# Model trunk with recurrent branches and a Strassen-form two-layer MLP

A Trainium2 kernel in Tile, and a series of changes to it. Each change is traced through the code, then its result is given.

The kernel runs a trunk over 2048 prompt and 32 sample columns: projections, gated recurrent and S5 branches, a norm, and then a two-layer MLP on three column groups. For each of 16 hidden chunks `mlp1` forms seven block products, and `mlp2_seven` takes up to four chunks at a time and adds seven more products into `acc`; the last two chunks of group 2 go through `weights2` and `mlp2_plain` instead. `split` turns every MLP operand into a float32r half and its remainder, and each product is three matmuls over those halves per contraction block. Raw weights rotate over tags `l` and `t` by `RAWS`, split operands over `h` and `s` by `SLOTS`, and weight loads follow each other on the `SP` queue through `last_w`. Tracked tile accesses order the engines and DMAs, and a tile gets its slot only when the earlier holder's readers are done.

## The inputs

The reference program's inputs, by name, type and shape:

~~~text
x_prompt: float32 [1, 2048, 1024]
x_sample: float32 [8, 4, 1024]
state_conv: float32 [1, 8, 3, 512]
state_rglru_h: float32 [1, 8, 512]
state_s5_re: float32 [1, 8, 32, 64]
state_s5_im: float32 [1, 8, 32, 64]
c_prompt: float32 [1, 1024]
c_sample: float32 [8, 1024]
ada_w: float32 [1, 1024, 6144]
ada_b: float32 [1, 6144]
in_proj: float32 [1, 1024, 1536]
conv_w: float32 [1, 4, 512]
conv_b: float32 [1, 512]
rg_wr: float32 [1, 8, 64, 64]
rg_br: float32 [1, 8, 64]
rg_wi: float32 [1, 8, 64, 64]
rg_bi: float32 [1, 8, 64]
rg_lam: float32 [1, 512]
s5_a_re: float32 [1, 32, 64]
s5_a_im: float32 [1, 32, 64]
s5_log_dt: float32 [1, 32]
s5_b_re: float32 [1, 32, 64, 16]
s5_b_im: float32 [1, 32, 64, 16]
s5_c_re: float32 [1, 32, 16, 64]
s5_c_im: float32 [1, 32, 16, 64]
s5_d: float32 [1, 32, 16]
glu_w: float32 [1, 512, 512]
glu_b: float32 [1, 512]
out_proj: float32 [1, 1024, 1024]
ln1_g: float32 [1, 1024]
ln1_b: float32 [1, 1024]
mlp_w1: float32 [1, 1024, 4096]
mlp_b1: float32 [1, 4096]
mlp_w2: float32 [1, 4096, 1024]
mlp_b2: float32 [1, 1024]
ln2_g: float32 [1, 1024]
ln2_b: float32 [1, 1024]
~~~

## The kernel

This version passes the check below. Parts that the changes do not touch are left out, as marked.

~~~python
import math
from contextlib import ExitStack
import concourse.bass as bass
import concourse.tile as tile
from concourse import mybir
from concourse.masks import make_identity
from concourse._compat import with_exitstack
F32 = mybir.dt.float32
F32R = mybir.dt.float32r
I32 = mybir.dt.int32
AF = mybir.ActivationFunctionType
ALU = mybir.AluOpType
PSUM = bass.MemoryType.PSUM
DRAM = bass.MemoryType.DRAM
P = 128
D = 1024
KD = D // P
TP = 2048
NS, JS = 8, 4
TS = NS * JS
T = TP + TS
FF = 4096
G, NST, KC = 32, 64, 16
L = 8
NCH = TP // L
NC2 = NCH + 2 * NS
ALPHA = 2.0 ** 0.25
EPS = 1e-5
MAGIC = 12582912.0
@with_exitstack
def trunk(ctx: ExitStack, tc: tile.TileContext, *args):
# ... lines 32 to 35 left out
    V, S, Q, PE, SP = nc.vector, nc.scalar, nc.gpsimd, nc.tensor, nc.sync
    def tt(eng, out, in0, in1, op):
        return eng.tensor_tensor(out=out, in0=in0, in1=in1, op=op)
    def mul(eng, out, x, y):
        return tt(eng, out, x, y, ALU.mult)
    def add(eng, out, x, y):
        return tt(eng, out, x, y, ALU.add)
    def sub(eng, out, x, y):
        return tt(eng, out, x, y, ALU.subtract)
    def ts(eng, out, in0, s1, s2=None, op0=ALU.mult, op1=ALU.add):
        if s2 is None:
            eng.tensor_scalar(out, in0, s1, None, op0)
        else:
            eng.tensor_scalar(out, in0, s1, s2, op0, op1)
    def stt(out, in0, s, in1, op0=ALU.mult, op1=ALU.add):
        return V.scalar_tensor_tensor(out, in0, s, in1, op0, op1)
    def act(out, in_, f, **kw):
        return S.activation(out, in_, f, **kw).ins
    def f32(ap):
        return ap.bitcast(F32)
    def after_all(firsts, thens):
        for x in thens:
            for y in firsts:
                tc.add_manual_dep(x, y.name, mybir.DependencyInfo(mybir.DependencyClass.NoSync,
                                                                  mybir.DependencyReason.DATA), reason="table order")
    def split(hi, lo, src, eng):
        act(hi, src, AF.Copy)
        return sub(eng, lo, src, f32(hi))
    cst = ctx.enter_context(tc.tile_pool(name="cst", bufs=1))
    dr = ctx.enter_context(tc.tile_pool(name="dr", bufs=1, space=DRAM))
    def ctile(shape, nm, dt=F32):
        return cst.tile(shape, dt, tag=nm, name=nm)
    def dtile(shape, nm):
        return dr.tile(shape, F32, tag=nm, name=nm)
# ... lines 70 to 73 left out
    Xd = dtile([4, P, T], "Xd")
    Nd = dtile([KD, P, T], "Nd")
    Od = {g: dtile([4, 4, P, 704], f"Od{g}") for g in (1, 2)}
    Cd = dtile([2, 2, KD, P, 348], "Cd")
    BCd = dtile([4, P, 2, 8, P], "BCd")
    Td = dtile([240, 512], "Td")
    ident = ctile([P, P], "ident")
    make_identity(nc, ident)
    rowsA = [("ada_b", 48)]
    rowsB = [("mlp_b1", 32), ("conv_w", 16), ("conv_b", 4), ("rg_br", 4), ("rg_bi", 4), ("rg_lam", 4), ("glu_b", 4),
             ("mlp_b2", 8), ("ln1_g", 8), ("ln1_b", 8)]
    vec = {}
    mods = ctile([P, 48, 9], "mods")
# ... lines 87 to 98 left out
    def rpool(name, bufs=1):
        return tc.tile_pool(name=name, bufs=bufs, side="right", reuse_waits="tile")
    def lpool(name, bufs=1):
        return tc.tile_pool(name=name, bufs=bufs, reuse_waits="tile")
    def bank(name, bufs=1):
        return tc.tile_pool(name=name, bufs=bufs, space=PSUM, reuse_waits="tile")
    psum = ctx.enter_context(bank("ps"))
    def ptile(shape, tag, nm):
        return psum.tile(shape, F32, tag=tag, name=nm, bufs=2)
    rp = ctx.enter_context(lpool("rp"))
    def raw_tile(nm):
        return rp.tile([P, D], F32, tag="raw", name=nm, bufs=3)
# ... lines 111 to 115 left out
    def wslot(nm, which, pool, bufs=5):
        return pool.tile([P, D], F32R, tag="w" + which, name=which + nm, bufs=bufs)
    def wpair(nm, src, eng, pool, view=None, scale=None, after_ins=None, hi_on_v=False):
        raw = stage[0]("r" + nm)
        with tc.issue_after(after_ins) if after_ins is not None else ExitStack():
            last_pair[0] = SP.dma_start(raw if view is None else view(raw), src).ins
        wh, wl = wslot(nm, "h", pool), wslot(nm, "l", pool)
        if scale is None:
            if hi_on_v:
                V.tensor_copy(wh, raw)
                sub(eng, wl, raw, f32(wh))
            else:
                split(wh, wl, raw, eng)
        else:
            ts(V, wh, raw, scale)
            stt(wl, raw, scale, f32(wh), ALU.mult, ALU.subtract)
        return wh, wl
    def by_k(t):
        return t.rearrange("p (k c) -> p k c", k=KD)
    def ada_load(sec, k, t):
        last_pair[0] = SP.dma_start(t, ada_w[k * P:(k + 1) * P, sec * D:(sec + 1) * D]).ins
        return t
    def ada_mm(pa, k, ws):
        for e, w in enumerate(ws):
            for n in range(2):
                q = 64 * n + 32 * e
                PE.matmul(pa[q:q + 32, :], cT[:, k + e, :], w[:, n * 512:n * 512 + 512], start=(k == 0),
                          stop=(k == KD - 2), tile_position=(0, q))
    def ada_fin(pa, sec):
        sb = raw_tile(f"adasb{sec}")[:, 0:512]
        V.tensor_copy(sb, pa)
        pm = ptile([P, 4, 2, 9], "C", f"pm{sec}")
        for k in range(4):
            PE.matmul(pm[:, k, :], sb[:, k * P:k * P + P], sel, start=True, stop=True)
        add(V, mods[:, sec * 8:sec * 8 + 8, :].rearrange("p (n k) s -> p k n s", n=2), pm,
            vec["ada_b"][:, sec * 8:sec * 8 + 8].rearrange("p (n k) -> p k n", n=2).unsqueeze(3).to_broadcast([P, 4, 2, 9]))
    def load_w(m, eng, pool, after_ins=None):
        wh, wl = wpair(f"win{m}", inw[:, m * P:m * P + P].rearrange("(k p) c -> p k c", p=P), eng, pool, by_k,
                       after_ins=after_ins)
        return by_k(wh), by_k(wl)
    RAW_GATE = (6, 7)
    GLU_BANKS, OUT_BANKS = "AB", "DB"
    def small(nm, n=4):
        return ctile([P, n], nm)
# ... lines 160 to 189 left out
    def rg_tile(rg, nm, tag, dt=F32, bufs=1, w=288):
        return rg.tile([P, 4, w], dt, tag=tag, name=nm, bufs=bufs)
    def rg_weights(rg):
        wgh = rg.tile([P, 2, 4, P], F32R, tag="wgh", name="wgh")
        wgl = rg.tile([P, 2, 4, P], F32R, tag="wgl", name="wgl")
        wgr = rg.tile([P, 2, 4, P], F32, tag="xc", name="wgr", bufs=2)
# ... lines 196 to 201 left out
        sct = rg.tile([24, 512], F32, tag="rr", name="sct")
        SP.dma_start(sct, a["state_conv"][0].rearrange("s w f -> (s w) f"))
        sht = rg.tile([8, 512], F32, tag="gi", name="sht")
# ... lines 205 to 209 left out
        xas = rg.tile([P, 4, NS, 7], F32, tag="xas", name="xas")
        V.tensor_copy(xas[:, :, :, 0:3], pst[:, :, 0:24].rearrange("p f (s w) -> p f s w", w=3))
        h0s = rg.tile([P, 4, NS], F32, tag="h0s", name="h0s")
# ... lines 213 to 262 left out
    def rg_scan(rg, pi):
# ... lines 264 to 280 left out
        if last:
            a0 = rr[:, :, npr:n].rearrange("p f (s j) -> p f s j", j=JS)[:, :, :, 0]
            b0 = gi[:, :, npr:n].rearrange("p f (s j) -> p f s j", j=JS)[:, :, :, 0]
            t8 = rg.tile([P, 4, NS], F32, tag="t8", name="t8")
# ... lines 285 to 290 left out
        hp = rg.tile([P, 4], F32, tag="hp", name=f"hp{pi}", bufs=2)
# ... lines 292 to 298 left out
        yh = pool.tile([P, 4, 288], F32R, tag="yah", name=f"yah{pi}")
        yl = pool.tile([P, 4, 288], F32R, tag="yal", name=f"yal{pi}")
        split(yh[:, :, :n], yl[:, :, :n], gt[:, :, :n], Q)
        b["ya"] = (yh, yl)
    with lpool("ab") as ab:
        def halves(nm):
            return [(ab.tile([P, 4, 288], F32R, tag="hh", name=f"{nm}h{q}", bufs=4),
                     ab.tile([P, 4, 288], F32R, tag="hl", name=f"{nm}l{q}", bufs=4)) for q in range(2)]
        def proj(w, hs, nt, nm):
            wh, wl = w
            acc = ptile([P, 288], "A", nm)
            for k in range(KD):
                hh, hl = hs[k // 4]
                kk = k % 4
                PE.matmul(acc[:, :nt], wh[:, k, :], hh[:, kk, :nt], start=(k == 0), stop=False)
                PE.matmul(acc[:, :nt], wh[:, k, :], hl[:, kk, :nt], start=False, stop=False)
                PE.matmul(acc[:, :nt], wl[:, k, :], hh[:, kk, :nt], start=False, stop=(k == KD - 1))
            return acc
        def piece(hb):
            return hb * 256, 256 + (TS if hb == 7 else 0)
        u_out = {}
        WX = V, Q, Q, Q
        XB, WB = 4, 4
        def load_x(hb):
            xst[hb] = []
            for i in range(2):
                x = f32(wslot(f"x{hb}_{i}", "lh"[i], wpb))
                with tc.issue_after(u_out[hb - XB] if hb > 4 else last_pair[0]):
                    last_pair[0] = SP.dma_start(x, xp[hb * 256 + i * P:hb * 256 + i * P + P, :]).ins
                xst[hb].append(x)
        def make_h(hb):
            t0, nt = piece(hb)
            hfs = [ab.tile([P, 4, 288], F32, tag="hf", name=f"hf{hb}_{q}", bufs=2) for q in range(2)]
# ... lines 332 to 375 left out
        BARE = 2
        free = iter(["hh", "hl"] * 4)
        def early_tile(nm):
            return ab.tile([P, 4, 288], F32, tag=next(free), name=nm, bufs=4).rearrange("p f t -> p (f t)")[:, 0:D]
# ... lines 380 to 390 left out
        for nm, rows in (("A", rowsA), ("B", rowsB)):
            n = sum(r for _, r in rows)
            rt = ab.tile([P, 4, 288], F32, tag="hf", name="rt" + nm, bufs=2)[:, 0, 0:P]
# ... lines 394 to 399 left out
        def ada_early(sec, tile_):
            pa = ptile([P, 512], "D", f"pa{sec}")
            for k in range(0, KD, 2):
                ada_mm(pa, k, [ada_load(sec, k + e, tile_(f"ada{sec}_{k + e}")) for e in range(2)])
                for _ in range(2):
                    if vjobs:
                        S.dma_start(*vjobs.pop(0))
            return pa
        def vec_fin(nm):
            rt, rows, n = vec.pop(nm)
            ps = ptile([P, P], "C", "vps" + nm)
            PE.transpose(ps[:, :n], rt[:n, :], ident[:n, :n])
            vt = ctile([P, n], "vec" + nm)
            V.tensor_copy(vt, ps[:, :n])
            o = 0
            for key, r in rows:
                vec[key] = vt[:, o:o + r]
                o += r
# ... lines 418 to 435 left out
        def put_u(hb, m, xb, shift=None):
            ncc = 32 + (16 if hb == 7 else 0)
            if shift is not None:
                ts(V, xb[:, :, 0:32], xb[:, :, 0:32], shift, None, ALU.add)
            u_out[hb] = SP.dma_start(Ud[m, :, :, hb * 32:hb * 32 + ncc].rearrange("j p c -> p j c"), xb[:, :, :ncc]).ins
        for hb in range(8):
# ... lines 442 to 449 left out
            for m in range(4):
# ... lines 451 to 456 left out
                else:
                    xb = ab.tile([P, L, 48], F32, tag="stg", name=f"xb{hb}_{m}", bufs=4)
# ... lines 459 to 469 left out
        def load_h(hb):
            t0, nt = piece(hb)
            hs = halves(f"b{hb}")
            for q in range(2):
                hh, hl = hs[q]
                hf = ab.tile([P, 4, 288], F32, tag="hf", name=f"hg{hb}_{q}", bufs=2)
# ... lines 476 to 491 left out
        RG_AT = 5
        PAIR_U = [2.0 * i for i in range(16)] + [99]
        for hb in range(8):
# ... lines 495 to 511 left out
            for m in range(8):
# ... lines 513 to 517 left out
                st = ab.tile([P, 384], F32, tag="stg", name=f"st{hb}_{m}", bufs=4)
# ... lines 519 to 532 left out
    AG = ctile([P, KD], "AG")
    AB = ctile([P, KD, 9], "AB")
# ... lines 535 to 545 left out
    def rstd_of(pool, mv, nm, np_):
        r = pool.tile([P, 1], F32, tag="rstd", name=nm, bufs=2)[:np_]
        v = pool.tile([P, 1], F32, tag="rvar", name=nm + "v", bufs=2)[:np_]
        t = pool.tile([P, 1], F32, tag="rtmp", name=nm + "t", bufs=2)[:np_]
        ts(V, v, mv[:, 1:2], EPS, None, ALU.add)
        V.tensor_scalar(t.bitcast(I32), v.bitcast(I32), 1, None, ALU.arith_shift_right)
        V.tensor_scalar(r.bitcast(I32), t.bitcast(I32), -1.0, 1597463007.0, ALU.mult, ALU.add)
        ts(V, v, v, -0.5, None, ALU.mult)
        for _ in range(3):
            stt(t, r, v, r, ALU.mult, ALU.mult)
            stt(r, t, 1.5, r, ALU.add, ALU.mult)
        return r
    HW = 348
# ... lines 559 to 561 left out
    NCK = FF // P // 2
    h2 = {}
    def h2_tile(pool, nm, gidx, n):
        h2[nm] = [pool.tile([P, 4, n * HW], F32R, tag=f"h2{nm}{x}", name=f"h2{nm}{x}{gidx}") for x in "hl"]
# ... lines 566 to 578 left out
    def sums(ra, rb, w):
        a1, a2, b1, b2 = ra[..., :w], ra[..., w:], rb[..., :w], rb[..., w:]
        sub(V, a1, a2, a1)
        sub(V, a2, b2, a2)
        sub(V, b2, b2, a1)
        sub(V, b1, b1, b2)
    def h2_put(nm, kk, o, x, eng):
        n = x.shape[-1]
        ks = kk if isinstance(kk, int) else slice(*kk)
        split(h2[nm][0][:, ks, o:o + n], h2[nm][1][:, ks, o:o + n], x, eng)
    def first_rows(kk, hs, tile_):
        g0, npr, w = groups[0]
        rr = []
        for h in hs:
            r = tile_(f"nf{kk}_{h}_{len(hs)}")[:, :2 * w]
            last_w[0] = SP.dma_start(r, Nd[4 * h + kk, :, g0:g0 + 2 * w]).ins
            affine(r.unsqueeze(1), (4 * h + kk,), 0, len(hs) == 1)
            rr.append(r)
        return rr
    def first_h(tile_):
        w = groups[0][2]
        for nm, n in (("b1", 1), ("t13", 2), ("t42", 2)):
            h2_tile(p5r, nm, 0, n)
        for kk in range(4):
            ra, rb = first_rows(kk, (0, 1), tile_)
            h2_put("b1", kk, 0, ra[:, :w], Q)
            sums(ra, rb, w)
            h2_put("t13", kk, 0, ra, Q)
            h2_put("t42", kk, 0, rb, V)
    def first_b2(tile_):
        h2_tile(p5[0], "b2", 0, 2)
        for kk in range(4):
            rb, = first_rows(kk, (1,), tile_)
            h2_put("b2", kk, 0, rb, V if kk % 2 else Q)
# ... lines 613 to 639 left out
                h2_put(nm, (kk, kk + 2), o, x, CE[gidx - 1][e])
            e += 1
            yield
    CE = (Q, V, Q, Q, Q, V, V), (Q, V, Q, Q, Q, V, V)
    w1, w2 = a["mlp_w1"][0], a["mlp_w2"][0]
    turn4 = {"s": 0, "r": 0}
    SLOTS, RAWS = ["hhhhhs"], ["ltltltltl"]
    def quad(kind, nm):
        pat = (SLOTS if kind == "s" else RAWS)[0]
        x = pat[turn4[kind] % len(pat)]
        turn4[kind] += 1
        t = p5[0].tile([P, D], F32R, tag="slot" + x, name=nm, bufs=1 if x == "s" else 4) if x in "st" else wslot(nm, x, wpa)
        return t if kind == "s" else f32(t)
    def w_load(t, src):
        with ExitStack() as es:
            if last_w[0] is not None:
                es.enter_context(tc.issue_after(last_w[0]))
            last_w[0] = SP.dma_start(t, src).ins
    def operand(nm, v):
        t = quad("s", nm)
        hi, lo = (t[:, 512 * i:512 * i + 512].rearrange("p (a b) -> p a b", a=v.shape[1]) for i in range(2))
        split(hi, lo, v, Q)
        return hi, lo
    def order_of(gidx, c):
        if c:
            return "a11", "a12", "s2", "s1", "s3", "s4", "a22"
        return ("a11", "a12", "s4", "s2", "s1", "s3", "a22") if gidx else ("a11", "s2", "s1", "s3", "a22", "a12", "s4")
    def weights(gidx, c):
        nm = f"{gidx}_{c}"
        r = []
        for h in range(2):
            t = stage[0](f"rw1{h}_{nm}").rearrange("p (k c) -> p k c", k=4)
            w_load(t, w1[512 * h:512 * h + 512, c * 256:c * 256 + 256].rearrange("(k p) c -> p k c", p=P))
            r.append(t)
        a11, a21 = r[0][:, :, 0:P], r[0][:, :, P:2 * P]
        a12, a22 = r[1][:, :, 0:P], r[1][:, :, P:2 * P]
        at = {"a11": a11, "a12": a12, "a22": a22, "s1": a21, "s2": a11, "s3": a21, "s4": a12}
        ops, led = {}, False
        for key in order_of(gidx, c):
            if key[0] == "s" and not led:
                led = True
                add(V, a21, a21, a22)
                sub(V, a11, a21, a11)
            if key == "s3":
                sub(V, a21, a22, a11)
            elif key == "s4":
                sub(V, a12, a12, a11)
            ops[key] = operand(f"w1{key}_{nm}", at[key])
        return ops
    def weights2(gidx, c):
        r = []
        for f in range(2):
            t = stage[0](f"rw2{f}_{gidx}_{c}")
            w_load(t, w2[(2 * c + f) * P:(2 * c + f) * P + P, :])
            r.append(t)
        return [[operand(f"w2{f}{s_}_{gidx}_{c}", r[f][:, 512 * s_:512 * s_ + 512].unsqueeze(1)) for f in range(2)]
                for s_ in range(2)]
    p4_cm = lpool("p4")
    p4 = p4_cm.__enter__()
    turns = {}
    def rot(tags, nm):
        turns[tags] = turns.get(tags, -1) + 1
        return ptile([P, 512], tags[turns[tags] % len(tags)], nm)
# ... lines 703 to 705 left out
    def glu_in(pi):
        last = pi == 7
        npr = 256
        n = npr + (TS if last else 0)
        c0, ncp = pi * 32, 32
        ncc = ncp + (16 if last else 0)
        if pi:
            gy = p4.tile([P, 4, 288], F32, tag="gy", name=f"gy{pi}")
        else:
            gy = raw_tile("gy0").rearrange("p (f t) -> p f t", f=4)
        for f in range(4):
            SP.dma_start(gy[:, f, :npr].rearrange("p (i c) -> p i c", i=L),
                         Yd[f, :, :, c0:c0 + ncp].rearrange("i p c -> p i c"))
        if last:
            Q.tensor_copy(gy[:, :, npr:n], ysm)
        if pi:
            gyh = p4.tile([P, 4, 288], F32R, tag="gyh", name=f"gyh{pi}")
            gyl = p4.tile([P, 4, 288], F32R, tag="gyl", name=f"gyl{pi}")
# ... lines 724 to 729 left out
    for k in range(2):
        wh, wl = wpair(f"glu{k}", a["glu_w"][0][2 * k * P:2 * k * P + 2 * P, :].rearrange("(k p) c -> p k c", p=P), V, wpa,
                       lambda t: t.rearrange("p (k c) -> p k c", k=2))
        gw.append((wh.rearrange("p (k c) -> p k c", k=2), wl.rearrange("p (k c) -> p k c", k=2)))
    hgb = p4.tile([P, 4], F32, tag="hgb", name="hgb")
    ts(V, hgb, vec["glu_b"], 0.5, None, ALU.mult)
# ... lines 736 to 753 left out
    ysm = p4.tile([P, 4, TS], F32, tag="ysm", name="ysm")
# ... lines 755 to 758 left out
    def glu_block(pi):
# ... lines 760 to 763 left out
        yh = p4.tile([P, 4, 288], F32R, tag="ybh", name=f"ybh{pi}", bufs=2)
        yl = p4.tile([P, 4, 288], F32R, tag="ybl", name=f"ybl{pi}", bufs=2)
        glu_t = []
        for m in range(4):
            ms = slice(m * P, m * P + P)
            ac = gate_ps[0](f"glu{pi}_{m}")
            for k in range(4):
                wh, wl = gw[k // 2]
                kk = k % 2
                PE.matmul(ac[:, :n], wh[:, kk, ms], gyh[:, k, :n], start=(k == 0), stop=False)
                PE.matmul(ac[:, :n], wh[:, kk, ms], gyl[:, k, :n], start=False, stop=False)
                PE.matmul(ac[:, :n], wl[:, kk, ms], gyh[:, k, :n], start=False, stop=(k == 3))
# ... lines 776 to 791 left out
    def out_block(pi, ya, yb):
        t0 = pi * 256
        tiles = ([(256, TS, True)] if pi == 7 else []) + [(0, P, False), (P, P, False)]
        for ti, (o, w, smp) in enumerate(tiles):
# ... lines 796 to 798 left out
            if smp:
# ... lines 800 to 808 left out
                os_ = p4.tile([P, D], F32, tag="res", name="os")
# ... lines 810 to 832 left out
    DEFER = (1, 2)
    deferred = []
    def norm(pi, ti, xt, w, smp, t, pool):
        st = pool.tile([P, 2, 6], F32, tag="st5", name=f"st_{pi}_{ti}", bufs=2)
        mv = pool.tile([P, 2], F32, tag="mv5", name=f"mv_{pi}_{ti}", bufs=2)
# ... lines 838 to 846 left out
        else:
            nT = pool.tile([P, D], F32, tag="res", name=f"nT{pi}_{ti}").rearrange("p (k t) -> p k t", k=KD)
# ... lines 849 to 855 left out
    def state_out():
        for nm, src, n in (("h", hout, 36), ("c", cout, 108)):
            pst = ptile([P, P], "C", "pst" + nm)[:n]
            PE.transpose(pst, src.rearrange("p f i -> p (f i)"), ident)
            ho = p4.tile([P, P], F32, tag="o" + nm, name="o" + nm)[:n]
# ... lines 861 to 871 left out
    g1r = p4.tile([P, D], F32, tag="g1r", name="g1r")
    g1_rows(g1r, 0, P)
    rg_conv(rg, 2)
    for pi in range(8):
# ... lines 876 to 879 left out
        if pi == 7:
# ... lines 881 to 883 left out
            def spare(tags, bufs, n):
                it = iter(tags * 3)
                return lambda nm: p4.tile([P, n], F32, tag=next(it), name=nm, bufs=bufs)
# ... lines 887 to 904 left out
    with lpool("p5") as p5_:
        p5.append(p5_)
        acc = p5_.tile([P, 4, 4, HW], F32, tag="acc", name="acc")
        PRODUCTS = (("a11", "b11", True, (0,)), ("s1", "t1", False, (2, 3)), ("a12", "b21", False, (0,)),
                    ("s2", "t2", True, (2,)), ("s4", "b22", False, (2,)), ("s3", "t3", True, (3,)),
                    ("a22", "t4", True, (1,)))
        def block(q):
            return acc[:, 2 * q:2 * q + 2].rearrange("p a j t -> p (a j) t")
        def mlp1(gidx, c, wts=None):
            g0, npr, w = groups[gidx]
            ops = wts or weights(gidx, c)
            nm = f"{gidx}_{c}"
            hid = [p5_.tile([P, 2, HW], F32, tag="hid", name=f"hid{q}_{nm}", bufs=8) for q in range(2)]
            hid = [t[:, :, :w] for t in hid]
            def prod(key, rt, o, on=None):
                ps = rot(M1_BANKS, f"m1{key}_{nm}")[:, :w] if on is None else on
                wh, wl = ops[key]
                hh, hl = h2[rt]
                for k in range(4):
                    for i, (x, h) in enumerate(((wh, hh), (wh, hl), (wl, hh))):
                        PE.matmul(ps, x[:, k, :], h[:, k, o:o + w], start=(on is None and k + i == 0),
                                  stop=(k == 3 and i == 2), skip_group_check=on is not None)
                return ps
            def vt(v):
                return p5r.tile([P, HW], F32, tag="v", name=f"{v}_{nm}", bufs=3)[:, :w]
            def bias(f):
                return vec["mlp_b1"][:, 2 * c + f:2 * c + f + 1]
            def square(v, on_act=False):
                if on_act:
                    act(v, v, AF.Relu)
                    act(v, v, AF.Square)
                else:
                    stt(v, v, 0.0, v, ALU.max, ALU.mult)
            def put(f, q, ps, s):
                v = hid[q][:, f, :]
                stt(v, ps, bias(f), s, ALU.add, ALU.add)
                square(v, SQA[2 * f + q])
            s1, u2, u4 = vt("s1"), vt("u2"), vt("u4")
            v01, v10 = hid[1][:, 0, :], hid[0][:, 1, :]
            x = p5_s = None
            for key in order_of(gidx, c):
                if key == "a11":
                    x = prod(key, "b1", 0)
                    act(s1, x, AF.Copy)
                elif key == "a12":
                    put(0, 0, prod(key, "b2", 0), s1)
                elif key == "s2":
                    prod(key, "t42", w, x)
                    act(u2, x, AF.Copy)
                elif key == "s1":
                    p5_s = prod(key, "t13", 0)
                    add(V, u4, p5_s, u2)
                    if gidx and not c:
                        add(V, v01, v01, u4)
                        square(v01, SQA[1])
                elif key == "s3":
                    prod(key, "t13", w, x)
                    act(u2, x, AF.Copy)
                    put(1, 1, p5_s, u2)
                elif key == "s4":
                    ps = prod(key, "b2", w)
                    if gidx and not c:
                        act(v01, ps, AF.Identity, bias=bias(0))
                    else:
# ... lines 969 to 975 left out
        def behind(key, nm):
            return tc.issue_after(lows[nm]) if key in BEH else ExitStack()
        def part(nm, v):
            hh = p5_.tile([P, 2, HW], F32R, tag="hidh", name="h" + nm, bufs=PB)[:, :, :v.shape[2]]
            hl = p5_.tile([P, 2, HW], F32R, tag="hidl", name="l" + nm, bufs=PB)[:, :, :v.shape[2]]
            lows[nm.split('_', 1)[1]] = split(hh, hl, v, V).ins
            return hh, hl
        def mlp2_seven(gidx, c0, hids, steps=None):
            g0, npr, w = groups[gidx]
            pairs = []
            for i in range(0, len(hids), 2):
                av = {}
                for key, c, h in (("a11", 0, 0), ("a21", 0, 1), ("a22", 1, 1), ("a12", 1, 0)):
                    t = stage[0](f"q{key}_{gidx}_{c0 + i}").rearrange("p (f d) -> p f d", f=2)
                    r0 = 2 * (c0 + i + c) * P
                    w_load(t, w2[r0:r0 + 2 * P, 512 * h:512 * h + 512].rearrange("(f p) d -> p f d", p=P))
                    av[key] = t
                pairs.append((f"{gidx}_{c0 + i}", av, {"b11": hids[i][0], "b12": hids[i][1], "b21": hids[i + 1][0],
                                                       "b22": hids[i + 1][1]}))
            def lead(av, key, dst, x, y, op=sub):
                op(V, av[dst], av[x], av[y])
                av[key] = av[dst]
            def tail(bv, key, dst, x, y):
                sub(V, bv[dst], bv[x], bv[y])
                bv[key] = bv[dst]
            def prepare(l, nm, av, bv):
                if l == "s1":
                    with behind("s1", nm):
                        lead(av, "s1", "a21", "a21", "a22", add)
                    with behind("t1", nm):
                        tail(bv, "t1", "b12", "b12", "b11")
                elif l == "s2":
                    with behind("s2", nm):
                        lead(av, "s2", "a11", "s1", "a11")
                    with behind("t2", nm):
                        tail(bv, "t2", "t1", "b22", "t1")
                elif l == "s4":
                    with behind("s4", nm):
                        lead(av, "s4", "a12", "a12", "s2")
                elif l == "s3":
                    with behind("s3", nm):
                        lead(av, "s3", "s1", "a22", "s2")
                    with behind("t3", nm):
                        tail(bv, "t3", "b11", "t2", "b11")
                elif l == "a22":
                    with behind("t4", nm):
                        tail(bv, "t4", "b21", "b21", "t2")
            taken = [c0 > 0] * 4
            banks = None
            for l, r, grows, to in PRODUCTS:
                rs = []
                for nm, av, bv in pairs:
                    prepare(l, nm, av, bv)
                    rs.append(part(f"{r}_{nm}", bv[r]))
                fresh = not (grows and banks)
                if not grows:
                    ps = [rot(M2_BANKS, f"m2{l}_{gidx}_{c0}_{b}")[:, :w] for b in range(4)]
                else:
                    if fresh:
                        banks = [ptile([P, 512], X_BANKS[b], f"m2x_{gidx}_{c0}_{b}")[:, :w] for b in range(4)]
                    ps = banks
                for s_ in range(2):
                    for n, ((nm, av, bv), (hh, hl)) in enumerate(zip(pairs, rs)):
                        wh, wl = operand(f"w2{l}{s_}_{nm}", av[l][:, :, 256 * s_:256 * s_ + 256])
                        for jj in range(2):
                            js = slice(jj * P, jj * P + P)
                            for f in range(2):
                                for e, (x, h) in enumerate(((wh, hh), (wh, hl), (wl, hh))):
                                    PE.matmul(ps[2 * s_ + jj], x[:, f, js], h[:, f, :], start=(fresh and n + f + e == 0),
                                              stop=(n == len(pairs) - 1 and f + e == 3), skip_group_check=not fresh)
                    for b in (2 * s_, 2 * s_ + 1):
                        for q in to:
                            dst = acc[:, q, b, :w]
# ... lines 1049 to 1054 left out
                if steps:
                    next(steps, None)
        def finish(gidx, av, r, k, t, n):
            np_ = max(0, min(n, groups[gidx][1] - t))
            if np_:
                act(av[:, :np_], av[:, :np_], AF.Identity, scale=G2[:, k, 0:1], bias=AB[:, k, 0:1])
            if np_ < n:
                sv = av[:, np_:n].rearrange("p (s j) -> p s j", j=JS)
                mul(V, sv, sv, G2[:, k, 1:9].unsqueeze(2).to_broadcast([P, NS, JS]))
                add(V, sv, sv, AB[:, k, 1:9].unsqueeze(2).to_broadcast([P, NS, JS]))
            stt(av, r, AG[:, k:k + 1], av)
        def mlp2_plain(gidx, sts, t0, n, ahead=None):
            g0, npr, w = groups[gidx]
            ops = [(wh, hh[:, f, t0:t0 + n], hl[:, f, t0:t0 + n]) for wh, (hh, hl) in sts for f in range(2)]
            for dt_ in (0, 4, 1, 5, 2, 6, 3, 7):
                ds_ = slice(dt_ % 4 * P, dt_ % 4 * P + P)
                if ahead:
                    ahead.pop(0)()
                ps = rot("AB" if t0 else "ABCD", f"m2_{gidx}_{t0}_{dt_}")
                for i, (wh, hh, hl) in enumerate(ops):
                    xh, xl = wh[dt_ // 4][i % 2]
                    PE.matmul(ps[:, :n], xh[:, 0, ds_], hh, start=(i == 0), stop=False)
                    PE.matmul(ps[:, :n], xh[:, 0, ds_], hl, start=False, stop=False)
                    PE.matmul(ps[:, :n], xl[:, 0, ds_], hh, start=False, stop=(i == len(ops) - 1))
                for q in range(2):
                    lo, hi = max(t0, q * w), min(t0 + n, q * w + w)
                    mid = min(hi, npr)
                    if lo < hi:
                        av = block(q)[:, dt_, lo - q * w:mid - q * w]
                        if dt_ in ON_ACT[t0 > 0] and mid - lo > P:
                            ft = p5r.tile([P, HW], F32, tag="v", name=f"ft_{t0}_{dt_}", bufs=3)[:, :mid - lo]
                            act(ft, ps[:, lo - t0:mid - t0], AF.Copy, scale=G2[:, dt_, 0:1])
                            add(Q, av, av, ft)
                        else:
                            stt(av, ps[:, lo - t0:mid - t0], G2[:, dt_, 0:1], av)
                    if mid < hi:
                        t32 = p5_.tile([P, NS, JS], F32, tag="t32", name=f"t32_{dt_}", bufs=2)
                        mul(V, t32, ps[:, mid - t0:hi - t0].rearrange("p (s j) -> p s j", j=JS),
                            G2[:, dt_, 1:9].unsqueeze(2).to_broadcast([P, NS, JS]))
                        av = block(q)[:, dt_, mid - q * w:hi - q * w].rearrange("p (s j) -> p s j", j=JS)
                        add(V, av, av, t32)
        def spill(gidx):
            w = groups[gidx][2]
            for i in (0, 2, 3, 1):
                k = 4 * (i % 2)
                SP.dma_start(Cd[gidx, i // 2, k:k + 4, :, :w].rearrange("k p t -> p k t"), acc[:, i, :, :w])
        def ln2(gidx, q, o, w, gb, last=False, ends=((0, 0), (0, 0)), banks="CC"):
            g0, npr, hw = groups[gidx]
            t = q * hw + o
            if gidx == 2:
                y = quad("r", f"y5_{gidx}{q}_{o}")
                src = block(q)[:, :, o:o + w]
            else:
                y = raw_tile(f"y5_{gidx}{q}_{o}")
                src = y.rearrange("p (k t) -> p k t", k=KD)[:, :, :w]
                res = p5_.tile([P, D], F32, tag="res", name=f"n5_{gidx}{q}_{o}").rearrange("p (k t) -> p k t", k=KD)[:, :, :w]
# ... lines 1111 to 1115 left out
            with tc.high_priority():
                st = p5_.tile([P, 2, 6], F32, tag="st5", name=f"st5_{gidx}{q}_{o}", bufs=2)
# ... lines 1118 to 1125 left out
                mv = p5_.tile([P, 2], F32, tag="mv5", name=f"mv5_{gidx}{q}_{o}", bufs=2)
                V.bn_aggr(mv[:w], st[:w])
                rs = p5_.tile([P, 1], F32, tag="rs5", name=f"rs5_{gidx}{q}_{o}", bufs=2)[:w]
# ... lines 1129 to 1134 left out
                hv = p5_.tile([P, 2], F32, tag="hv5", name=f"hv5_{gidx}{q}_{o}", bufs=2)[:w]
# ... lines 1136 to 1138 left out
                if not last:
                    nm = p5_.tile([P, 1], F32, tag="nm5", name=f"nm5_{gidx}{q}_{o}", bufs=2)[:w]
# ... lines 1141 to 1157 left out
        def ln2_rows(gidx):
            gb = []
            for key in ("ln2_g", "ln2_b"):
                t = raw_tile(f"{key}{gidx}")
                src = a[key]
                SP.dma_start(t, bass.AP(tensor=src.tensor, offset=src.offset, ap=[[0, P], [1, D]]))
                gb.append(t)
            return gb
        BEH = ("s4", "t3", "t4")
        SQA = (0, 1, 1, 1)
        PB = 3
        M1_BANKS, M2_BANKS, X_BANKS = "ADB", "CD", "ABAB"
        LATE = range(2, 14, 2)
        STAGE = range(4, 12)
        epst = sel[:, 0, 0:1]
        V.memset(epst, EPS)
        stage[0] = lambda nm: quad("r", nm)
        nxt = weights(0, 1)
        parts_ = iter("hlhl")
        first_b2(lambda nm: f32(p5_.tile([P, 2, HW], F32R, tag="hid" + next(parts_), name=nm, bufs=PB)).rearrange("p f t -> p (f t)"))
        late = []
        DEFC = 0
        for gidx in range(3):
            c0 = 0
            while c0 < NCK - 2 * (gidx == 2):
                hids = []
                for c in range(c0, min(c0 + 4, NCK - 2 * (gidx == 2))):
                    hids.append(mlp1(gidx, c, wts))
                    wts, nxt = nxt, None
# ... lines 1187 to 1189 left out
                    if late and c in LATE:
                        q, o = late.pop(0)
                        if gb is None:
                            gb = ln2_rows(gidx - 1)
                        ln2(gidx - 1, q, o, min(P, groups[gidx - 1][2] - o), gb)
                    if not gidx and c in STAGE:
                        i = STAGE.index(c)
                        stage_h(1 + i // 4, i % 4, raw_tile)
                steps = None
                if gidx < 2 and c == NCK - 1:
                    steps = conv_h(gidx + 1, raw_tile)
                mlp2_seven(gidx, c0, hids, steps)
                if steps:
                    wts = weights(gidx + 1, 0)
                    for _ in steps:
                        pass
                    spill(gidx)
                c0 += len(hids)
            late = [(q, o) for q in range(2) for o in range(0, groups[gidx][2], P)]
            gb = None
        hids = [mlp1(2, c) for c in (NCK - 2, NCK - 1)]
        g0, npr, w = groups[2]
        sts = []
        for i, tag in enumerate(("b1", "t42")):
            h2_tile(p5r, tag, 3, 1 if i == 0 else 2)
            hh, hl = (t.rearrange("p k t -> p (k t)")[:, :4 * w].rearrange("p (f t) -> p f t", f=2) for t in h2[tag])
            for q in range(2):
                split(hh[:, :, q * w:q * w + w], hl[:, :, q * w:q * w + w], hids[i][q], V)
            sts.append((weights2(2, NCK - 2 + i), (hh, hl)))
            SLOTS[0] = "slll"
            turn4["s"] = 0
        def fin_row(k):
            r = raw_tile(f"na{k}")[:, :2 * w]
            SP.dma_start(r, Nd[k, :, g0:g0 + 2 * w])
            for q in range(2):
                finish(2, block(q)[:, k, :w], r[:, q * w:q * w + w], k, q * w, w)
        rows = [lambda k=k: fin_row(k) for k in (0, 4, 1, 5, 2, 6, 3, 7)]
        PARTS = ((0, 436, ((0, 116), (116, 115), (231, 115), (346, 90))), (436, 256, ((564, 128), (436, 128))))
        ON_ACT = (), (0, 4)
        VV, VQ, QQ = (1, 1), (1, 0), (0, 0)
        ENDS = (VQ, VQ), (QQ, QQ), (VQ, VQ), (QQ, QQ), (VQ, VV), None
        LT_BANKS = "CC", "DD", "CC", "DD", "AB", "CC"
# ... lines 1232 to 1257 left out
def s5(ctx, nc, tc, a, outs, rpool, ps, ident, scratch, o):
    V, S, Q, PE, SP = nc.vector, nc.scalar, nc.gpsimd, nc.tensor, nc.sync
# ... lines 1260 to 1263 left out
    W = 48
    last = o["last"]
    def load(out, in_):
        with tc.issue_after(last[0]):
            SP.dma_start(out, in_)
    PB = slice(32, 48)
    GB = slice(0, 32)
    top, bot = slice(0, 64), slice(64, 128)
    def tp(shape, nm):
        return ps(shape, "C", nm)
    def yp(shape, nm):
        return ps(shape, "B", nm)
    sc = ctx.enter_context(rpool("s5c"))
    def keep(shape, nm):
        return sc.tile(shape, F32, tag=nm, name=nm)
    rho = keep([P, 16], "rho")
    A4r = keep([P, 32], "A4r")
    A4i = keep([P, 32], "A4i")
    H0 = keep([P, 8, 32], "H0")
    H0w = keep([P, 8, 32], "H0w")
    VS = keep([P, 8, 32], "VS")
    FIN = keep([P, 2, 16], "FIN")
    Es = keep([P, 16, 2, 16], "Es")
    def turn(eng, E, f0, f1, w):
        src = E[:, :, :, 0:w]
        sh = list(src.shape)
        mul(eng, f0, src, E[:, :, 0:1, w - 1:w].to_broadcast(sh))
        mul(eng, f1, src, E[:, :, 1:2, w - 1:w].to_broadcast(sh))
        sub(eng, E[:, :, 0, w:2 * w], f0[:, :, 0], f1[:, :, 1])
        add(eng, E[:, :, 1, w:2 * w], f0[:, :, 1], f1[:, :, 0])
    with rpool("s5b") as pool:
        def one(shape, nm, dt=F32):
            return pool.tile(shape, dt, tag=nm, name=nm)
        def slot(shape, nm, i):
            return pool.tile(shape, F32, tag=f"slot{i}", name=nm)
        def small(nm, n=W):
            return one([P, n], "s5" + nm)
# ... lines 1301 to 1341 left out
        PR = one([P, 9, W], "PR")
        PI = one([P, 9, W], "PI")
# ... lines 1344 to 1410 left out
        CT = []
# ... lines 1412 to 1448 left out
        for b in range(4):
            gs = slice(8 * b, 8 * b + 8)
            Bx = slot(shp, f"Bx{b}", 0)
            CA = slot(shp, f"CA{b}", 1)
            tm = slot(shp, f"tm{b}", 2)
            def pb(q):
                return q[:, gs, :].unsqueeze(3).to_broadcast(shp)
            def kb(q):
                return q.unsqueeze(2).to_broadcast(shp)
# ... lines 1458 to 1497 left out
    def pt_(shape, nm, tag, dt=F32, bufs=1):
        return pool.tile(shape, dt, tag=tag, name=nm, bufs=bufs)
    def pair(p, spare):
        b, q = divmod(p, 4)
        g0 = 2 * q
        U = pt_([P, 2, NC2], f"U{p}", "U", bufs=2)
# ... lines 1504 to 1506 left out
        M = pt_([P, 2, 2, P], f"M{p}", "M", bufs=2)
# ... lines 1508 to 1511 left out
        E = pt_([P, 2, NCH], f"E{p}", "E", bufs=2)
# ... lines 1513 to 1597 left out
_INS = ["x_prompt", "x_sample", "state_conv", "state_rglru_h", "state_s5_re", "state_s5_im", "c_prompt", "c_sample",
# ... lines 1599 to 1601 left out
_OUTS = [((1, 2048, 1024), "float32"), ((8, 4, 1024), "float32"), ((1, 1, 3, 512), "float32"),
# ... lines 1603 to 1605 left out
def kernel(**inputs):
# ... lines 1607 to 1613 left out
    for name in _INS:
        v = _np.ascontiguousarray(inputs[name])
        arrays[f"in_{name}_dram"] = v
        args.append(nc.dram_tensor(f"in_{name}_dram", v.shape, _mybir.dt.from_np(v.dtype), kind="ExternalInput").ap())
    for i, (shape, dtype) in enumerate(_OUTS):
        dt = _mybir.dt.from_np(_np.dtype(dtype))
        args.append(nc.dram_tensor(f"out_{i}_dram", shape, dt, kind="ExternalOutput").ap())
# ... lines 1621 to 1625 left out
~~~

## The check

Each version is built for the chip and then run in the instruction-level simulator with its race detector on. The run must end, and the outputs must be finite and agree with the reference within bounds. A version can fail by a data race (a PSUM bank conflict among them), a semaphore race, a deadlock, NaN or inf, wrong values, a read of memory that it has not written, or a refusal by the build. The simulator fills memory that was never written with NaN and refuses most reads of bytes that still belong to an earlier tile. Tile gives a tile its slot at its first write; tiles of one tag take their slots in the order in which the code first writes them, while other ready work may be reordered; a deadlock over slots is found when the kernel is built.

## Change 1, to the kernel above

~~~diff
--- before.py
+++ after.py
@@ -77,6 +77,7 @@
     Cd = dtile([2, 2, KD, P, 348], "Cd")
     BCd = dtile([4, P, 2, 8, P], "BCd")
     Td = dtile([240, 512], "Td")
+    W1d = dr.tile([16, 7, P, D], F32, tag="W1d", name="W1d")
     ident = ctile([P, P], "ident")
     make_identity(nc, ident)
     rowsA = [("ada_b", 48)]
@@ -643,29 +644,41 @@
     CE = (Q, V, Q, Q, Q, V, V), (Q, V, Q, Q, Q, V, V)
     w1, w2 = a["mlp_w1"][0], a["mlp_w2"][0]
     turn4 = {"s": 0, "r": 0}
-    SLOTS, RAWS = ["hhhhhs"], ["ltltltltl"]
+    SLOTS, RAWS, READY = ["hhhhhs"], ["ltltltltl"], "hhhhhs"
+    turn4["c"] = 0
+    KEYS = ("a11", "a12", "a22", "s1", "s2", "s3", "s4")
     def quad(kind, nm):
-        pat = (SLOTS if kind == "s" else RAWS)[0]
+        pat = READY if kind == "c" else (SLOTS if kind == "s" else RAWS)[0]
         x = pat[turn4[kind] % len(pat)]
         turn4[kind] += 1
         t = p5[0].tile([P, D], F32R, tag="slot" + x, name=nm, bufs=1 if x == "s" else 4) if x in "st" else wslot(nm, x, wpa)
-        return t if kind == "s" else f32(t)
+        return f32(t) if kind == "r" else t
     def w_load(t, src):
         with ExitStack() as es:
             if last_w[0] is not None:
                 es.enter_context(tc.issue_after(last_w[0]))
             last_w[0] = SP.dma_start(t, src).ins
-    def operand(nm, v):
+    def both(t, n):
+        return [t[:, 512 * i:512 * i + 512].rearrange("p (a b) -> p a b", a=n) for i in range(2)]
+    def operand(nm, v, keep=None):
         t = quad("s", nm)
-        hi, lo = (t[:, 512 * i:512 * i + 512].rearrange("p (a b) -> p a b", a=v.shape[1]) for i in range(2))
+        hi, lo = both(t, v.shape[1])
         split(hi, lo, v, Q)
+        if keep is not None:
+            SP.dma_start(keep, f32(t))
         return hi, lo
+    def kept(nm, src, n):
+        t = quad("c", nm)
+        w_load(f32(t), src)
+        return both(t, n)
     def order_of(gidx, c):
         if c:
             return "a11", "a12", "s2", "s1", "s3", "s4", "a22"
         return ("a11", "a12", "s4", "s2", "s1", "s3", "a22") if gidx else ("a11", "s2", "s1", "s3", "a22", "a12", "s4")
     def weights(gidx, c):
         nm = f"{gidx}_{c}"
+        if gidx:
+            return {key: kept(f"w1{key}_{nm}", W1d[c, KEYS.index(key)], 4) for key in order_of(gidx, c)}
         r = []
         for h in range(2):
             t = stage[0](f"rw1{h}_{nm}").rearrange("p (k c) -> p k c", k=4)
@@ -684,7 +697,7 @@
                 sub(V, a21, a22, a11)
             elif key == "s4":
                 sub(V, a12, a12, a11)
-            ops[key] = operand(f"w1{key}_{nm}", at[key])
+            ops[key] = operand(f"w1{key}_{nm}", at[key], W1d[c, KEYS.index(key)])
         return ops
     def weights2(gidx, c):
         r = []
~~~

The change stores group 0's split first-layer weights in a new DRAM tensor `W1d`, and groups 1 and 2 load them from there through `kept` instead of recomputing them. Two things are to be checked: whether every `W1d` block that `kept` loads was stored earlier by `operand`, and whether the tags `quad` gives the closing `weights2` calls name slots that can be freed before those tiles are needed.

`operand` stores each group-0 block after `split` fills both halves. Every list in `order_of` names all seven keys, and `kept` reads the same `W1d[c, KEYS.index(key)]` of a tracked tile. The loads find stored data.

The second closing call uses `"slll"`, so `w200_2_15` needs the single buffer of `slots`. Every `mlp2_plain` output sums both chunks. At `t0` 0, outputs 0 and 2 hold both `A` banks until `w200_2_15` exists. At `t0` 436, output 0 needs an `A` bank and reads `w200_2_14` and `w210_2_14`; outputs 6 and 7 need `B` banks that clear only after its `t32`. Any first-call tile on `s` closes a circle, so the passing kernel enters `"hhhhhs"` at letter 0 or 1.

Groups 1 and 2 now skip 2 · 16 · 7 = 224 `operand` calls (2 modulo 6). Entry moves to letter 4 or 5: `w210_2_14` or `w200_2_14` holds `s`. `w200_2_15` waits for that tile, the tile for output 0 at 436, that output for `A`, and `A` for `w200_2_15`.

Verdict: it deadlocks.

Result: the version deadlocked.

~~~text
DeadlockException: Deadlock detected!
Tile w200_2_15_22376 (needed by I-22377, InstActivation from kernel.py::53) is waiting for a slot of tag 'slots' of pool 'p5' (bufs=1); all of that tag's slots are held by w200_2_14_22354.
Tile m2_2_436_0_22704 (needed by I-22705, InstMatmult from kernel.py::1089) is waiting for a slot of tag 'A' of pool 'ps' (bufs=2); all of that tag's slots are held by m2_2_0_0_22396, m2_2_0_2_22488.
Tile m2_2_436_6_22793 (needed by I-22794, InstMatmult from kernel.py::1089) is waiting for a slot of tag 'B' of pool 'ps' (bufs=2); all of that tag's slots are held by m2_2_436_4_22723, m2_2_436_5_22759.
If the tiles on a line above must be live at the same time, raise bufs= for their tag or give some of them another tag.
  line 1634, in kernel: with _tile.TileContext(nc, schedule_with_timeline_sim=True) as tc:
~~~

## Change 2, to the kernel above

~~~diff
--- before.py
+++ after.py
@@ -77,6 +77,7 @@
     Cd = dtile([2, 2, KD, P, 348], "Cd")
     BCd = dtile([4, P, 2, 8, P], "BCd")
     Td = dtile([240, 512], "Td")
+    W1d = dr.tile([16, 7, P, D], F32, tag="W1d", name="W1d")
     ident = ctile([P, P], "ident")
     make_identity(nc, ident)
     rowsA = [("ada_b", 48)]
@@ -643,29 +644,41 @@
     CE = (Q, V, Q, Q, Q, V, V), (Q, V, Q, Q, Q, V, V)
     w1, w2 = a["mlp_w1"][0], a["mlp_w2"][0]
     turn4 = {"s": 0, "r": 0}
-    SLOTS, RAWS = ["hhhhhs"], ["ltltltltl"]
+    SLOTS, RAWS, READY = ["hhhhhs"], ["ltltltltl"], "hhhhhs"
+    turn4["c"] = 0
+    KEYS = ("a11", "a12", "a22", "s1", "s2", "s3", "s4")
     def quad(kind, nm):
-        pat = (SLOTS if kind == "s" else RAWS)[0]
+        pat = READY if kind == "c" else (SLOTS if kind == "s" else RAWS)[0]
         x = pat[turn4[kind] % len(pat)]
         turn4[kind] += 1
         t = p5[0].tile([P, D], F32R, tag="slot" + x, name=nm, bufs=1 if x == "s" else 4) if x in "st" else wslot(nm, x, wpa)
-        return t if kind == "s" else f32(t)
+        return f32(t) if kind == "r" else t
     def w_load(t, src):
         with ExitStack() as es:
             if last_w[0] is not None:
                 es.enter_context(tc.issue_after(last_w[0]))
             last_w[0] = SP.dma_start(t, src).ins
-    def operand(nm, v):
+    def both(t, n):
+        return [t[:, 512 * i:512 * i + 512].rearrange("p (a b) -> p a b", a=n) for i in range(2)]
+    def operand(nm, v, keep=None):
         t = quad("s", nm)
-        hi, lo = (t[:, 512 * i:512 * i + 512].rearrange("p (a b) -> p a b", a=v.shape[1]) for i in range(2))
+        hi, lo = both(t, v.shape[1])
         split(hi, lo, v, Q)
+        if keep is not None:
+            SP.dma_start(keep, f32(t))
         return hi, lo
+    def kept(nm, src, n):
+        t = quad("c", nm)
+        w_load(f32(t), src)
+        return both(t, n)
     def order_of(gidx, c):
         if c:
             return "a11", "a12", "s2", "s1", "s3", "s4", "a22"
         return ("a11", "a12", "s4", "s2", "s1", "s3", "a22") if gidx else ("a11", "s2", "s1", "s3", "a22", "a12", "s4")
     def weights(gidx, c):
         nm = f"{gidx}_{c}"
+        if gidx:
+            return {key: kept(f"w1{key}_{nm}", W1d[c, KEYS.index(key)], 4) for key in order_of(gidx, c)}
         r = []
         for h in range(2):
             t = stage[0](f"rw1{h}_{nm}").rearrange("p (k c) -> p k c", k=4)
@@ -684,7 +697,7 @@
                 sub(V, a21, a22, a11)
             elif key == "s4":
                 sub(V, a12, a12, a11)
-            ops[key] = operand(f"w1{key}_{nm}", at[key])
+            ops[key] = operand(f"w1{key}_{nm}", at[key], W1d[c, KEYS.index(key)])
         return ops
     def weights2(gidx, c):
         r = []
@@ -1210,6 +1223,8 @@
         hids = [mlp1(2, c) for c in (NCK - 2, NCK - 1)]
         g0, npr, w = groups[2]
         sts = []
+        SLOTS[0], RAWS[0] = "hhhh", "tttt"
+        turn4.update(s=0, r=0)
         for i, tag in enumerate(("b1", "t42")):
             h2_tile(p5r, tag, 3, 1 if i == 0 else 2)
             hh, hl = (t.rearrange("p k t -> p (k t)")[:, :4 * w].rearrange("p (f t) -> p f t", f=2) for t in h2[tag])
@@ -1218,6 +1233,8 @@
             sts.append((weights2(2, NCK - 2 + i), (hh, hl)))
             SLOTS[0] = "slll"
             turn4["s"] = 0
+        RAWS[0] = "ltltltltl"
+        turn4["r"] = 0
         def fin_row(k):
             r = raw_tile(f"na{k}")[:, :2 * w]
             SP.dma_start(r, Nd[k, :, g0:g0 + 2 * w])
~~~

The change saves group 0's split first-layer weights in `W1d`, reloads them in groups 1 and 2, and sets new `SLOTS` and `RAWS` patterns around the closing `weights2` calls. Two things are to be checked: whether the tiles of those calls take slots whose earlier holders can finish first, and whether each `W1d` block is stored complete before `kept` reads it.

The first call starts `"hhhh"` at letter 0 and takes four of five `h` buffers; the second follows `"slll"` and takes the one `s` and three of five `l`. Their four raw tiles follow `"tttt"`, and `slott` has four buffers. A chunk's seven `kept` tiles share six buffers, and the seventh waits for the product of an earlier key, which reads no later weight. Earlier holders are operands and `kept` tiles read by products of `mlp1` and `mlp2_seven`, group 0's first-layer operands also by their stores, and raw tiles read by `add`, `sub` and `split`. None of those readers touches a closing tile, so all can finish and each slot comes free. Afterwards `"ltltltltl"` serves `ln2` from `t` and the two `l` buffers left.

`split` writes both 512-column halves of `t`, and `SP.dma_start(keep, f32(t))` reads all 1024 columns, so the store waits for both writers. `kept` loads the same `W1d[c, KEYS.index(key)]`. The Trainium skill's page "DMA: Bandwidth & Descriptors" states that queue order does not show one DMA another's bytes. `W1d` is a tracked tile, so a load waits for its store's completion. Both ends are float32 through `f32`, so the bits return unchanged.

Verdict: it passes the check.

Result: the version passed the check.

## Change 3, on top of change 2

~~~diff
--- before.py
+++ after.py
@@ -78,6 +78,7 @@
     BCd = dtile([4, P, 2, 8, P], "BCd")
     Td = dtile([240, 512], "Td")
     W1d = dr.tile([16, 7, P, D], F32, tag="W1d", name="W1d")
+    W2d = dr.tile([8, 7, 2, P, D], F32, tag="W2d", name="W2d")
     ident = ctile([P, P], "ident")
     make_identity(nc, ident)
     rowsA = [("ada_b", 48)]
@@ -644,7 +645,7 @@
     CE = (Q, V, Q, Q, Q, V, V), (Q, V, Q, Q, Q, V, V)
     w1, w2 = a["mlp_w1"][0], a["mlp_w2"][0]
     turn4 = {"s": 0, "r": 0}
-    SLOTS, RAWS, READY = ["hhhhhs"], ["ltltltltl"], "hhhhhs"
+    SLOTS, RAWS, READY = ["hhhhhs"], ["ltltltltl"], "hlthlthlthlthls"
     turn4["c"] = 0
     KEYS = ("a11", "a12", "a22", "s1", "s2", "s3", "s4")
     def quad(kind, nm):
@@ -677,8 +678,6 @@
         return ("a11", "a12", "s4", "s2", "s1", "s3", "a22") if gidx else ("a11", "s2", "s1", "s3", "a22", "a12", "s4")
     def weights(gidx, c):
         nm = f"{gidx}_{c}"
-        if gidx:
-            return {key: kept(f"w1{key}_{nm}", W1d[c, KEYS.index(key)], 4) for key in order_of(gidx, c)}
         r = []
         for h in range(2):
             t = stage[0](f"rw1{h}_{nm}").rearrange("p (k c) -> p k c", k=4)
@@ -697,7 +696,7 @@
                 sub(V, a21, a22, a11)
             elif key == "s4":
                 sub(V, a12, a12, a11)
-            ops[key] = operand(f"w1{key}_{nm}", at[key], W1d[c, KEYS.index(key)])
+            ops[key] = operand(f"w1{key}_{nm}", at[key])
         return ops
     def weights2(gidx, c):
         r = []
@@ -998,7 +997,7 @@
             pairs = []
             for i in range(0, len(hids), 2):
                 av = {}
-                for key, c, h in (("a11", 0, 0), ("a21", 0, 1), ("a22", 1, 1), ("a12", 1, 0)):
+                for key, c, h in () if gidx else (("a11", 0, 0), ("a21", 0, 1), ("a22", 1, 1), ("a12", 1, 0)):
                     t = stage[0](f"q{key}_{gidx}_{c0 + i}").rearrange("p (f d) -> p f d", f=2)
                     r0 = 2 * (c0 + i + c) * P
                     w_load(t, w2[r0:r0 + 2 * P, 512 * h:512 * h + 512].rearrange("(f p) d -> p f d", p=P))
@@ -1006,8 +1005,9 @@
                 pairs.append((f"{gidx}_{c0 + i}", av, {"b11": hids[i][0], "b12": hids[i][1], "b21": hids[i + 1][0],
                                                        "b22": hids[i + 1][1]}))
             def lead(av, key, dst, x, y, op=sub):
-                op(V, av[dst], av[x], av[y])
-                av[key] = av[dst]
+                if not gidx:
+                    op(V, av[dst], av[x], av[y])
+                    av[key] = av[dst]
             def tail(bv, key, dst, x, y):
                 sub(V, bv[dst], bv[x], bv[y])
                 bv[key] = bv[dst]
@@ -1049,7 +1049,11 @@
                     ps = banks
                 for s_ in range(2):
                     for n, ((nm, av, bv), (hh, hl)) in enumerate(zip(pairs, rs)):
-                        wh, wl = operand(f"w2{l}{s_}_{nm}", av[l][:, :, 256 * s_:256 * s_ + 256])
+                        at = W2d[c0 // 2 + n, KEYS.index(l), s_]
+                        if gidx:
+                            wh, wl = kept(f"w2{l}{s_}_{nm}", at, 2)
+                        else:
+                            wh, wl = operand(f"w2{l}{s_}_{nm}", av[l][:, :, 256 * s_:256 * s_ + 256], at)
                         for jj in range(2):
                             js = slice(jj * P, jj * P + P)
                             for f in range(2):
~~~

The change recomputes the first-layer weights in every group again and instead stores group 0's second-layer operands in `W2d`, which groups 1 and 2 reload through a new `READY` pattern. Two things are to be checked: whether `W2d` is indexed alike by its stores and its loads, and whether `kept` tiles and raw tiles sharing the `l` and `t` tags can always get their slots in code order.

`mlp2_seven` runs at `c0` 0, 4, 8 and 12, so `c0 // 2 + n` covers 0 to 7, inside the 8 of `W2d`. Every `l` in `PRODUCTS` is in `KEYS`, so group 0 stores 8 · 7 · 2 = 112 blocks; group 2's last call has one pair, index 6. Store and load share the expression `at`, and a block depends only on the weights and the pair. Each load finds its own operand, and `lead` leaves the empty `av` alone.

`"hlthlthlthlthls"` holds five `h`, five `l`, four `t` and one `s`, exactly the buffers of those tags. A `kept` tile is read by the twelve matmuls after it, which need `hh`, `hl` and a bank but no later weight tile. In groups 1 and 2 `mlp2_seven` loads no raw tile; those of `weights` are read by `add`, `sub` and `split`. Its seven operands have six buffers, but the seventh waits only for a product that reads one earlier operand. Each wait is for work that can finish. `W1d` has neither writer nor reader.

Verdict: it passes the check.

Result: the version passed the check.

## Change 4, on top of change 3

~~~diff
--- before.py
+++ after.py
@@ -678,6 +678,8 @@
         return ("a11", "a12", "s4", "s2", "s1", "s3", "a22") if gidx else ("a11", "s2", "s1", "s3", "a22", "a12", "s4")
     def weights(gidx, c):
         nm = f"{gidx}_{c}"
+        if gidx:
+            return {key: kept(f"w1{key}_{nm}", W1d[c, KEYS.index(key)], 4) for key in order_of(gidx, c)}
         r = []
         for h in range(2):
             t = stage[0](f"rw1{h}_{nm}").rearrange("p (k c) -> p k c", k=4)
@@ -696,7 +698,7 @@
                 sub(V, a21, a22, a11)
             elif key == "s4":
                 sub(V, a12, a12, a11)
-            ops[key] = operand(f"w1{key}_{nm}", at[key])
+            ops[key] = operand(f"w1{key}_{nm}", at[key], W1d[c, KEYS.index(key)])
         return ops
     def weights2(gidx, c):
         r = []
@@ -1227,8 +1229,6 @@
         hids = [mlp1(2, c) for c in (NCK - 2, NCK - 1)]
         g0, npr, w = groups[2]
         sts = []
-        SLOTS[0], RAWS[0] = "hhhh", "tttt"
-        turn4.update(s=0, r=0)
         for i, tag in enumerate(("b1", "t42")):
             h2_tile(p5r, tag, 3, 1 if i == 0 else 2)
             hh, hl = (t.rearrange("p k t -> p (k t)")[:, :4 * w].rearrange("p (f t) -> p f t", f=2) for t in h2[tag])
~~~

The change makes groups 1 and 2 load first-layer operands from `W1d` as well as second-layer ones from `W2d`, and drops the `SLOTS` and `RAWS` override before the closing `weights2` calls. Two things are to be checked: whether those calls draw tags whose slots can be released in time, and whether first- and second-layer `kept` tiles can share the `READY` rotation without a circular wait.

In the kernel at the top, groups 1 and 2 make 224 first-layer `operand` calls and 8 · 14 + 7 · 14 = 210 second-layer ones. All 434 are now `kept` loads counted in `turn4["c"]`, and 434 is 2 modulo 6. The closing call draws from `"hhhhhs"` wherever `turn4["s"]` stands; then `"slll"` puts `w200_2_15` on the single `slots` buffer.

At `t0` 436, outputs 6 and 7 need `B` banks that clear after output 0's `t32`, and output 0 reads `w200_2_15`. A first-call tile on `s` thus closes a circle, so the kernel at the top enters at letter 0 or 1. Entry is now 4 or 5: `w210_2_14` or `w200_2_14` holds `s`. Output 0 at 436 reads both and needs an `A` bank; outputs 0 and 2 at `t0` 0 hold both `A` banks, waiting for `w200_2_15`, which waits for `s`.

`READY` offers 15 slots, and each of the seven first-layer tiles is read by its own product alone, so that rotation is sound. The closing circle remains.

Verdict: it deadlocks.

Result: the version deadlocked.

~~~text
DeadlockException: Deadlock detected!
Tile w200_2_15_22099 (needed by I-22100, InstActivation from kernel.py::53) is waiting for a slot of tag 'slots' of pool 'p5' (bufs=1); all of that tag's slots are held by w200_2_14_22077.
Tile m2_2_436_0_22427 (needed by I-22428, InstMatmult from kernel.py::1095) is waiting for a slot of tag 'A' of pool 'ps' (bufs=2); all of that tag's slots are held by m2_2_0_0_22119, m2_2_0_2_22211.
Tile m2_2_436_6_22516 (needed by I-22517, InstMatmult from kernel.py::1095) is waiting for a slot of tag 'B' of pool 'ps' (bufs=2); all of that tag's slots are held by m2_2_436_4_22446, m2_2_436_5_22482.
If the tiles on a line above must be live at the same time, raise bufs= for their tag or give some of them another tag.
  line 1642, in kernel: with _tile.TileContext(nc, schedule_with_timeline_sim=True) as tc:
~~~
